# A change to a kernel

A Trainium2 kernel in raw Bass. Each change is traced through the code before it is run; then its result is given, and at the end why.

## The inputs

From the reference program:

~~~python
D_MODEL = 1024
BATCH = 1
SEQ = 512
DEPTH = 1
CTX_LEN = 256
GRID_W = 64
N_MIXERS = 3
ALPHA = (2 * DEPTH) ** 0.25
BETA = (8 * DEPTH) ** -0.25
LN_EPS = 1e-6
RMS_EPS = 1e-6
N_MOD = 6
FFN_HIDDEN = -(-8 * D_MODEL // (3 * 256)) * 256
POOL_WINDOWS = (2, 4, 8, 16)
N_POOL_GROUPS = len(POOL_WINDOWS)
POOL_GROUP_DIM = D_MODEL // N_POOL_GROUPS
HGRN_HEAD_DIM = 128
HGRN_HEADS = D_MODEL // HGRN_HEAD_DIM
HGRN_CHUNK = 64
NA_HEAD_DIM = 64
NA_HEADS = D_MODEL // NA_HEAD_DIM
NA_ROWS = 8
NA_COLS = 16
NA_QBLOCK = 16
NA_KBAND = 32
N_POOL_LAYERS = len(range(0, DEPTH, N_MIXERS))
N_HGRN_LAYERS = len(range(1, DEPTH, N_MIXERS))
N_NA_LAYERS = len(range(2, DEPTH, N_MIXERS))
DEPTH_2 = 2
N_MIXERS_2 = 2
N_MLA_LAYERS = (DEPTH_2 + 1) // N_MIXERS_2
N_HYENA_LAYERS = DEPTH_2 // N_MIXERS_2
MLA_HEADS = 8
QK_NOPE_DIM = 128
QK_ROPE_DIM = 64
V_HEAD_DIM = 128
Q_LORA_RANK = 384
KV_LORA_RANK = 256
MLA_IN_DIM = Q_LORA_RANK + KV_LORA_RANK + QK_ROPE_DIM
ROPE_THETA = 10000.0
def setup_inputs(seed=0):
    out = dict(first_inputs(seed))
    for name, value in second_inputs(seed + 1).items():
        if name != "x":
            out[name + "_2"] = value
    return out
def setup_inputs(seed=0):
    import zlib
    import numpy as np
    out = dict(_drawn_inputs(seed))
    spreads = {}
    factors = {'pool_scale': 8.0,
     'mla_g_q_2': 8.0,
     'mla_g_kv_2': 8.0,
     'hy_freq_2': 3.381,
     'ln2_g_2': 2.762,
     'hy_d_bias_2': 2.853,
     'ln2_b_2': 5.025}
    for name, (base, spread) in spreads.items():
        noise = np.random.default_rng([zlib.crc32(name.encode()), seed]).standard_normal(out[name].shape)
        drawn = base * np.exp(spread * noise) if base else spread * noise
        out[name] = __import__('jax').numpy.asarray(drawn.astype(out[name].dtype))
    for name, factor in factors.items():
        out[name] = (out[name] * factor).astype(out[name].dtype)
    return out
~~~

## The kernel

This version passes the check below. Parts that the changes do not touch are left out, as marked.

~~~python
import math
from contextlib import ExitStack, contextmanager
import numpy as np
import concourse.bass as bass
from concourse import mybir
F32 = mybir.dt.float32
F32R = mybir.dt.float32r
I32 = mybir.dt.int32
ACT = mybir.ActivationFunctionType
ALU = mybir.AluOpType
AX_X = mybir.AxisListType.X
P = 128
T = 512
D = 1024
KD = D // P
FF = 2816
KF = FF // P
CHUNK = 1024
HEADS, NOPE, ROPE, VD = 8, 128, 64, 128
RQ, RKV = 384, 256
KQ, KKV = RQ // P, RKV // P
POOL_WINDOWS = (2, 4, 8, 16)
PAD = 8
HALF = T // 2
# ... lines 25 to 27 left out
HY_EMB, HY_W = 33, 64
SM_SCALE = (NOPE + ROPE) ** -0.5
# ... lines 30 to 33 left out
ROUND = float(1.5 * 2 ** 23)
PI_LOW = 3.1415925
PARAMS = {}
# ... lines 37 to 44 left out
N_PARAMS = _at
N_GROUPS = 2
STREAM = (("pool", 2), ("up_1", 2 * KF), ("down_1", KF), ("mla_in", 6), ("mla_heads", 6 * N_GROUPS),
          ("mla_out", KD), ("up_2", 2 * KF), ("down_2", KF), ("hy_in", 24), ("hy_out", KD),
          ("up_3", 2 * KF), ("down_3", KF))
FIRST_CHUNK = {}
# ... lines 51 to 54 left out
N_CHUNKS = _at
class Val:
    def __init__(self, const, step=0):
        self.const, self.step = const, step
    def __add__(self, n):
        return Val(self.const + n, self.step)
    def __mul__(self, n):
        return Val(self.const * n, self.step * n)
    def half(self):
        assert self.step % 2 == 0
        return Val(self.const // 2, self.step // 2)
    def of(self, loop_index):
        return self.const if not self.step else loop_index * self.step + self.const
class Token:
    def __init__(self, count, val):
        self.count, self.val = count, val
    def before(self):
        assert self.val.step
        return Token(self.count, self.val + -self.val.step)
class Count:
    def __init__(self, handle):
        self.handle, self.val = handle, Val(0)
    def did(self, instruction, by=1):
        instruction.then_inc(self.handle, by)
        self.val = self.val + by
        return Token(self, self.val)
class Program:
    def __init__(self, nc, ctx):
        self.nc, self.ctx, self.index = nc, ctx, None
        self.pe, self.act, self.dve, self.pool = (self.count(n) for n in ("pe", "act", "dve", "pool"))
        self.raw = [self.count("raw_even"), self.count("raw_odd")]
        self.hi_done, self.lo_done = self.count("hi_done"), self.count("lo_done")
        self.used = self.count("chunk_used")
        self.everything = [self.pe, self.act, self.dve, self.pool, *self.raw, self.hi_done, self.lo_done, self.used]
    def count(self, name):
        return Count(self.ctx.enter_context(self.nc.semaphore("s_" + name)))
    def sb(self, ctx, name, shape, dt=F32):
        return ctx.enter_context(self.nc.sbuf_tensor(name, shape, dt))
    def wait(self, engine, *tokens):
        for t in tokens:
            if t is not None:
                engine.wait_ge(t.count.handle, t.val.of(self.index))
    @contextmanager
    def loop(self, n, per, extra=()):
        start = {c: c.val.const for c in self.everything + list(extra)}
        with self.nc.Fori(0, n) as i:
            self.index = i
            for c in start:
                c.val = Val(start[c], per.get(c, 0))
            yield i
        for c, v in start.items():
            assert c.val.const - v == per.get(c, 0), (c.handle, c.val.const - v, per.get(c, 0))
            c.val = Val(v + n * per.get(c, 0))
        self.index = None
def build_program(nc, a, out):
    ctx = ExitStack()
    with ctx:
        p = Program(nc, ctx)
        PE, SC, VE, GP, SP = nc.tensor, nc.scalar, nc.vector, nc.gpsimd, nc.sync
        pe, act, dve, pool, used = p.pe, p.act, p.dve, p.pool, p.used
        wait = p.wait
        X = p.sb(ctx, "x_residual", [P, KD, T])
        AH = p.sb(ctx, "act_hi", [P, KD, T], F32R)
        AL = p.sb(ctx, "act_lo", [P, KD, T], F32R)
        WR = p.sb(ctx, "w_raw", [P, 2, CHUNK])
        WH = p.sb(ctx, "w_hi", [P, 2, CHUNK], F32R)
        WL = p.sb(ctx, "w_lo", [P, 2, CHUNK], F32R)
        PV = p.sb(ctx, "params", [P, N_PARAMS])
        MOD = p.sb(ctx, "mod_x", [P, 48])
        AFF = p.sb(ctx, "affine", [P, 7, 2, KD])
# ... lines 125 to 129 left out
        ps = ctx.enter_context(nc.psum_tensor("ps", [P, 8, 512], F32))
        def par(name, k=0):
            at, n = PARAMS[name]
            assert k < n
            return PV[:, at + k:at + k + 1]
        def par_all(name):
            at, n = PARAMS[name]
            return PV[:, at:at + n]
        def f32(ap):
            return ap.bitcast(F32)
        def tile(buf, k):
            if not isinstance(k, Val) or not k.step:
                return buf[:, k.const if isinstance(k, Val) else k, :]
            return buf[:, bass.ds(k.of(p.index), 1), :].rearrange("p a b -> p (a b)")
        def mm3(o, lh, ll, rh, rl, start, stop, **kw):
            PE.matmul(o, lh, rh, start=start, stop=False, **kw)
            PE.matmul(o, lh, rl, start=False, stop=False, **kw)
            return PE.matmul(o, ll, rh, start=False, stop=stop, **kw)
        stream = a["w_stream"]
        def fetch(c):
            if c.step == 0 and c.const >= N_CHUNKS:
                return
            slot = c.const % 2
            if c.const >= 2:
                wait(SP, Token(p.lo_done, c + -1))
            src = stream[c.const] if not c.step else stream[bass.ds(c.of(p.index), 1)].rearrange("a p n -> (a p) n")
            p.raw[slot].did(SP.dma_start(WR[:, slot, :], src), 16)
        def split(c):
            if c.step == 0 and c.const >= N_CHUNKS:
                return
            slot = c.const % 2
            landed = Token(p.raw[slot], c.half() * 16 + 16)
            if c.const >= 2:
                wait(SC, Token(used, c + -1))
            wait(SC, landed)
            p.hi_done.did(SC.activation(WH[:, slot, :], WR[:, slot, :], ACT.Copy))
            wait(GP, Token(p.hi_done, c + 1))
            p.lo_done.did(GP.tensor_tensor(WL[:, slot, :], WR[:, slot, :], f32(WH[:, slot, :]), ALU.subtract))
        def take(c):
            split(c + 1)
            fetch(c + 2)
            wait(PE, Token(p.lo_done, c + 1))
            slot = c.const % 2
            return (WH[:, slot, :].rearrange("p (b m) -> p b m", m=P),
                    WL[:, slot, :].rearrange("p (b m) -> p b m", m=P))
        def per(chunks, **own):
            rises = {used: chunks, p.hi_done: chunks, p.lo_done: chunks, p.raw[0]: 8 * chunks, p.raw[1]: 8 * chunks}
            rises.update({{"pe": pe, "act": act, "dve": dve, "pool": pool}[k]: v for k, v in own.items()})
            return rises
        s_par, s_x, s_hy, s_con = p.count("params"), p.count("x"), p.count("hyena_small"), p.count("constants")
        got_par = s_par.did(SP.dma_start(PV[:, :], a["params"]), 16)
        VE.memset(ones[:, :], 1.0)
        VE.memset(minus_half[:, :], -0.5)
        made_ones = dve.did(VE.memset(mean_w[:, :], 1.0 / D))
        s1 = ExitStack()
        with s1:
            MR = 6
            MW = p.sb(s1, "mod_ring", [P, MR, CHUNK])
            sc = p.sb(s1, "silu_c", [P, KD])
            zt = p.sb(s1, "positions_features", [HY_EMB, T])
            fw1 = p.sb(s1, "fw1", [HY_EMB, HY_W])
            fws = p.sb(s1, "fw23_bias_freq", [HY_W, 2 * HY_W + 4])
            fwo = p.sb(s1, "fw_out", [HY_W, 2, 2, D])
            fsd = p.sb(s1, "fw_out_sum_diff", [HY_W, 2, 2, D])
            hid = p.sb(s1, "filter_hidden", [HY_W, T])
            red = p.sb(s1, "sin_turns", [HY_W, T])
            decay = p.sb(s1, "decay", [P, 4, D])
            tabr = p.sb(s1, "dft_raw", [P, 16, P])
            tabh = p.sb(s1, "dft_hi", [P, 16, P], F32R)
            tabl = p.sb(s1, "dft_lo", [P, 16, P], F32R)
            flt = p.sb(s1, "filter_taps", [P, 4, T])
            flh = p.sb(s1, "filter_taps_hi", [P, 4, T], F32R)
            fll = p.sb(s1, "filter_taps_lo", [P, 4, T], F32R)
            odd = p.sb(s1, "odd_spectrum", [P, 2, T])
            kspec = X[:, :, :].rearrange("p (f c) t -> p f c t", f=2)
            for dst, name in ((zt, "hy_z"), (fw1, "hy_fw1"), (fws, "hy_small")):
                got_small = s_hy.did(SP.dma_start(dst[:, :], a[name]), 16)
            got_fwo = s_con.did(SP.dma_start(fwo[:, :, :, :], a["hy_fw_out"]), 16)
            got_tab = s_con.did(SP.dma_start(tabr[:, :, :], a["dft_fwd"]), 16)
            got_decay = s_con.did(SP.dma_start(decay[:, :, :], a["decay"]), 16)
            s_spec = p.count("filter_io")
            got_ident = s_spec.did(SP.dma_start(ident[:, :], a["identity"]), 16)
            s_mod = [p.count(f"mod{i}") for i in range(MR)]
            mod_used = p.count("mod_used")
            for i in range(MR):
                s_mod[i].did(SP.dma_start(MW[:, i, :], a["mod_w"][i]), 16)
            wait(SC, got_par)
            got_sc = act.did(SC.activation(sc[:, :], par_all("c"), ACT.Silu))
            def reduce_sin(out_ap, arg, turns, np_):
                t = dve.did(VE.tensor_scalar(turns, arg, INV_2PI, ROUND, ALU.mult, ALU.add))
                wait(VE, t)
                t = dve.did(VE.tensor_scalar(turns, turns, ROUND, None, ALU.subtract))
                for part in (PI2_A, PI2_B, PI2_C):
                    wait(VE, t)
                    t = dve.did(VE.scalar_tensor_tensor(out=arg, in0=turns, scalar=-part, in1=arg,
                                                        op0=ALU.mult, op1=ALU.add))
                wait(VE, t)
                t = dve.did(VE.tensor_scalar(arg, arg, PI_LOW, -PI_LOW, ALU.min, ALU.max))
                if out_ap is None:
                    return t
                wait(SC, t)
                return act.did(SC.activation(out_ap, arg, ACT.Sin))
            wait(PE, got_small)
            mlp = pe.did(PE.matmul(ps[0:HY_W, 0, :], fw1[:, :], zt[:, :], start=True, stop=True))
            for layer in range(3):
                wait(VE, mlp, got_small)
                at = 2 * HY_W
                arg = flt[0:HY_W, 0, :]
                t = dve.did(VE.tensor_scalar(arg, ps[0:HY_W, 0, :], fws[:, at + layer:at + layer + 1],
                                             fws[:, at + 3:at + 4], ALU.add, ALU.mult))
                wait(VE, t)
                h_done = reduce_sin(hid[:, :], arg, red[:, :], HY_W)
                if layer < 2:
                    wait(PE, h_done)
                    mlp = pe.did(PE.matmul(ps[0:HY_W, 0, :], fws[:, layer * HY_W:(layer + 1) * HY_W], hid[:, :],
                                           start=True, stop=True))
            wait(VE, got_decay)
            dve.did(VE.tensor_tensor(fsd[:, 0, :, :], fwo[:, :, 0, :], fwo[:, :, 1, :], ALU.add))
            fsd_done = dve.did(VE.tensor_tensor(fsd[:, 1, :, :], fwo[:, :, 0, :], fwo[:, :, 1, :], ALU.subtract))
            th = dve.did(VE.tensor_copy(tabh[:, :, :], tabr[:, :, :]))
            wait(GP, th)
            tab_done = pool.did(GP.tensor_tensor(tabl[:, :, :], tabr[:, :, :], f32(tabh[:, :, :]), ALU.subtract))
            def mod_chunk(m, slot, landed, first):
                wait(PE, landed)
                if first:
                    wait(PE, got_sc)
                col = ps[:, 7, m:m + 1] if isinstance(m, int) else ps[:, 7, bass.ds(m.of(p.index), 1)]
                for k in range(KD):
                    ins = PE.matmul(col, MW[:, slot, k * P:(k + 1) * P], sc[:, k:k + 1],
                                    start=(k == 0), stop=(k == KD - 1))
                mod_used.did(ins)
            def mod_fetch(m, slot):
                wait(SP, Token(mod_used, m + (1 - MR)))
                s_mod[slot].did(SP.dma_start(MW[:, slot, :], a["mod_w"][bass.ds(m.of(p.index), 1)]
                                             .rearrange("a p n -> (a p) n")), 16)
            wait(PE, h_done, fsd_done)
            wait(VE, got_decay)
            rises = {pe: 4 * (1 + 4), dve: 4 * 12, act: 4 * (4 + 2), s_spec: 64}
            with p.loop(2, rises, extra=[s_spec]) as order:
                stored = Token(s_spec, s_spec.val)
                for n in range(2):
                    for kind in range(2):
                        for q in range(4):
                            fw = fsd[:, kind, bass.ds(order, 1), n * 512:(n + 1) * 512].rearrange("p a b -> p (a b)")
                            ins = PE.matmul(ps[:, q, :], hid[:, q * P:(q + 1) * P], fw, start=True, stop=True)
                        taps = pe.did(ins)
                        wait(VE, taps)
                        tok = []
                        for q in range(4):
                            tok.append(dve.did(VE.tensor_tensor(flt[:, q, :], ps[:, q, :],
                                                                decay[:, q, n * 512:(n + 1) * 512], ALU.mult)))
                        his = []
                        for q in range(4):
                            wait(SC, tok[q])
                            his.append(act.did(SC.activation(flh[:, q, :], flt[:, q, :], ACT.Copy)))
                        for q in range(4):
                            wait(VE, his[q])
                            lo = dve.did(VE.tensor_tensor(fll[:, q, :], flt[:, q, :], f32(flh[:, q, :]), ALU.subtract))
                        wait(PE, lo, tab_done)
                        for f in range(2):
                            if f == 1:
                                wait(PE, butterfly)
                            for parity in range(2):
                                for k in range(2):
                                    b = ((kind * 2 + parity) * 2 + k) * 2 + f
                                    ins = mm3(ps[:, 4 + parity, :], tabh[:, b, :], tabl[:, b, :],
                                              flh[:, 2 * parity + k, :], fll[:, 2 * parity + k, :], k == 0, k == 1)
                                got = pe.did(ins)
                            wait(SC, got)
                            copied = act.did(SC.activation(odd[:, f, :], ps[:, 5, :], ACT.Copy))
                            wait(VE, copied)
                            if kind == 0 and f == 0:
                                wait(VE, stored)
                            dve.did(VE.tensor_tensor(kspec[:, f, 2 * kind, :], ps[:, 4, :], odd[:, f, :], ALU.add))
                            butterfly = dve.did(VE.tensor_tensor(kspec[:, f, 2 * kind + 1, :], ps[:, 4, :],
                                                                 odd[:, f, :], ALU.subtract))
                    wait(SC, butterfly)
                    for f in range(2):
                        dst = a["spectra"][bass.ds(order, 1), n, f].rearrange("a p c t -> (a p) c t")
                        stored = s_spec.did(SC.dma_start(dst, kspec[:, f, :, :]), 16)
            spectra_stored = s_spec.val
            for m in range(MR):
                mod_chunk(m, m, Token(s_mod[m], Val(16)), m == 0)
            with p.loop(48 // MR - 1, {mod_used: MR, **{s: 16 for s in s_mod}}, extra=[mod_used, *s_mod]):
                for slot in range(MR):
                    m = Val(MR + slot, MR)
                    mod_fetch(m, slot)
                    mod_chunk(m, slot, Token(s_mod[slot], Val(32, 16)), False)
            wait(VE, Token(mod_used, mod_used.val))
            mod_done = dve.did(VE.tensor_tensor(MOD[:, :], ps[:, 7, 0:48], par_all("mod_b"), ALU.add))
            wait(SP, Token(s_spec, spectra_stored))
            for k in range(KD):
                got_x = s_x.did(SP.dma_start(X[:, k, :], a["xT"][k * P:(k + 1) * P, :]), 16)
            wait(VE, mod_done)
            SH1, SC1, G1, SH2, SC2, G2 = (MOD[:, 8 * i:8 * i + 8] for i in range(6))
            dve.did(VE.tensor_scalar(AFF[:, 0, 0, :], SC1, 1.0, None, ALU.add))
            t = dve.did(VE.tensor_scalar(AFF[:, 1, 1, :], SC2, 1.0, None, ALU.add))
            wait(VE, t)
            dve.did(VE.tensor_tensor(AFF[:, 1, 0, :], par_all("ln_g0"), AFF[:, 1, 1, :], ALU.mult))
            t = dve.did(VE.tensor_tensor(AFF[:, 1, 1, :], par_all("ln_b0"), AFF[:, 1, 1, :], ALU.mult))
            wait(VE, t)
            dve.did(VE.tensor_tensor(AFF[:, 1, 1, :], AFF[:, 1, 1, :], SH2, ALU.add))
            dve.did(VE.tensor_tensor(AFF[:, 0, 1, :], G1, par_all("pool_scale"), ALU.mult))
            for row, (g, b), alpha in ((2, ("ln_g0", "ln_b0"), ALPHA_1), (3, ("ln_g1", "ln_b1"), ALPHA_2),
# ... lines 334 to 337 left out
            stage1_dve = aff_done
        def layer_norm(tag, arrived, mean_by_sum, eps, to_a, keep, last=False):
            st = ExitStack()
            with st:
                sq = p.sb(st, f"{tag}_squares", [P, 2, T])
                val = p.sb(st, f"{tag}_values", [P, 2, T])
                settle(SC, VE)
                if mean_by_sum is not None:
                    wait(PE, arrived[-1], made_ones)
                    ins = PE.matmul(ps[:, 0, :], mean_w[:, :], mean_by_sum, start=True, stop=True)
                else:
                    for k in range(KD):
                        wait(PE, arrived[k])
                        ins = PE.matmul(ps[:, 0, :], mean_w[:, :], X[:, k, :], start=(k == 0), stop=(k == KD - 1))
                mean = pe.did(ins)
                wait(VE, mean)
                summed = [None] * KD
                for k in range(KD):
                    centred = dve.did(VE.tensor_tensor(X[:, k, :], X[:, k, :], ps[:, 0, :], ALU.subtract))
                    wait(SC, centred, summed[k - 2] if k >= 2 else None)
                    squared = act.did(SC.activation(sq[:, k % 2, :], X[:, k, :], ACT.Square))
                    wait(PE, squared)
                    for q in range(4):
                        ins = PE.matmul(ps[:, 1, q:q + 1], sq[:, k % 2, q * P:(q + 1) * P], ones[:, 0:1],
                                        start=(k == 0 and q == 0), stop=(k == KD - 1), skip_group_check=True)
                    summed[k] = pe.did(ins)
                wait(VE, summed[-1])
                t = dve.did(VE.tensor_scalar(stat[:, 0, :], ps[:, 1, 0:4], 1.0 / D, eps, ALU.mult, ALU.add))
                wait(GP, t)
                t = pool.did(GP.tensor_tensor(stat[:, 1, :], stat[:, 0, :], minus_half[:, :], ALU.pow))
                wait(PE, t)
                for q in range(4):
                    ins = PE.matmul(ps[:, 2, q * P:(q + 1) * P], stat[:, 1, q:q + 1].broadcast_to([P, P]),
                                    ident[:, :], start=True, stop=True, skip_group_check=True)
                rstd = pe.did(ins)
                wait(VE, rstd)
                ready, lows = [], []
                gain, bias = to_a if to_a is not None else (None, None)
                keep_g, keep_b = keep
                for k in range(KD):
# ... lines 378 to 384 left out
                    hi = act.did(SC.activation(AH[:, k, :], X[:, k, :], ACT.Identity,
                                               scale=gain[:, k:k + 1], bias=bias[:, k:k + 1]))
                    wait(VE, normed, lows[k - 2] if k >= 2 else None)
                    value = dve.did(VE.tensor_scalar(val[:, k % 2, :], X[:, k, :], gain[:, k:k + 1],
                                                     bias[:, k:k + 1], ALU.mult, ALU.add))
# ... lines 390 to 406 left out
        def settle(*engines):
            for engine in engines:
                wait(engine, *(Token(c, c.val) for c in (pe, act, dve, pool)))
        def conv3(dst, bank, taps, used_tok, free_tok):
            wait(SC, used_tok, free_tok)
            t = act.did(SC.activation(dst, ps[:, bank, :], ACT.Copy, scale=taps[1]))
            wait(VE, t)
            t = dve.did(VE.scalar_tensor_tensor(out=dst[:, 1:T], in0=ps[:, bank, 0:T - 1], scalar=taps[0],
                                                in1=dst[:, 1:T], op0=ALU.mult, op1=ALU.add))
            wait(VE, t)
            return dve.did(VE.scalar_tensor_tensor(out=dst[:, 0:T - 1], in0=ps[:, bank, 1:T], scalar=taps[2],
                                                   in1=dst[:, 0:T - 1], op0=ALU.mult, op1=ALU.add))
        def split_act(dst_hi, dst_lo, src, ready, hi_by=None):
            wait(VE, ready)
            hi = dve.did(VE.tensor_copy(dst_hi, src))
            wait(VE, hi)
            return dve.did(VE.tensor_tensor(dst_lo, src, f32(dst_hi), ALU.subtract))
        def column(name, k):
            at, n = PARAMS[name]
            if isinstance(k, Val) and k.step:
                return PV[:, bass.ds((k + at).of(p.index), 1)]
            k = k.const if isinstance(k, Val) else k
            return PV[:, at + k:at + k + 1]
        def ffn(tag, up, down, conv, a_ready, gate_col):
            st = ExitStack()
            with st:
                HH = p.sb(st, f"{tag}_hidden_hi", [P, KF, T], F32R)
                HL = p.sb(st, f"{tag}_hidden_lo", [P, KF, T], F32R)
                CA = p.sb(st, f"{tag}_value", [P, 2, T])
                CG = p.sb(st, f"{tag}_gate", [P, 2, T])
                HF = p.sb(st, f"{tag}_hidden", [P, 2, T])
                base_c = FIRST_CHUNK[up]
                settle(VE, SC)
                def multiply(c, bank, free, tiles):
                    wh, wl = take(c)
                    wait(PE, *free)
                    for k in range(KD):
                        if tiles is not None:
                            wait(PE, tiles[k])
                        ins = mm3(ps[:, bank, :], wh[:, k, :], wl[:, k, :], AH[:, k, :], AL[:, k, :],
                                  k == 0, k == KD - 1)
                    return used.did(ins)
                def finish_first(j, u, done, free):
                    if conv is None:
                        wait(SC, done, free)
                        return act.did(SC.activation(CG[:, u, :], ps[:, 2 * u, :], ACT.Silu))
                    return conv3(CA[:, u, :], 2 * u, [column(conv, j * 3 + s) for s in range(3)], done, free)
                def finish_second(j, u, first, done):
                    if conv is None:
                        wait(VE, first, done)
                        h = dve.did(VE.tensor_tensor(HF[:, u, :], CG[:, u, :], ps[:, 2 * u + 1, :], ALU.mult))
                        freed = h
# ... lines 459 to 467 left out
                def step(c, j, u, free_first, free_second, tiles, pend):
                    d0 = multiply(c, 2 * u, free_first, tiles)
                    fin = finish_second(*pend) if pend is not None else None
                    d1 = multiply(c + 1, 2 * u + 1, free_second, None)
                    f = finish_first(j, u, d0, free_first[-1] if free_first else None)
                    return (j, u, f, d1), fin
# ... lines 474 to 477 left out
                def moved(tok, step_):
                    return Token(tok.count, Val(tok.val.const, step_[tok.count]))
# ... lines 480 to 490 left out
                def ended(tok):
                    return Token(tok.count, Val(tok.val.const + n * tok.val.step))
                finish_second(Val(KF - 1), 1, ended(a1[2]), ended(a1[3]))
                hidden_done = Token(dve, dve.val)
                base_d = FIRST_CHUNK[down]
                def down_chunk(c, k, first, last_):
                    wh, wl = take(c)
                    for m in range(KD):
                        ins = mm3(ps[:, m, :], wh[:, m, :], wl[:, m, :], tile(HH, k), tile(HL, k), first, last_)
                        if last_:
                            banks.append(pe.did(ins))
                    return ins
                banks = []
                wait(PE, hidden_done)
                used.did(down_chunk(Val(base_d), 0, True, False))
                used.did(down_chunk(Val(base_d + 1), 1, False, False))
                with p.loop(KF // 2 - 2, per(2)):
                    for s in range(2):
                        used.did(down_chunk(Val(base_d + 2 + s, 2), Val(2 + s, 2), False, False))
                used.did(down_chunk(Val(base_d + KF - 2), KF - 2, False, False))
                last_ins = down_chunk(Val(base_d + KF - 1), KF - 1, False, True)
                wait(PE, banks[-1])
                used.did(PE.nop())
                arrived = []
                for m in range(KD):
                    wait(VE, banks[m])
                    factor = gate_col[:, m:m + 1] if gate_col is not None else 1.0
                    arrived.append(dve.did(VE.scalar_tensor_tensor(out=X[:, m, :], in0=ps[:, m, :], scalar=factor,
                                                                   in1=X[:, m, :], op0=ALU.mult, op1=ALU.add)))
                return arrived
        def out_linear(tag, layer, rh, rl, tiles, st):
            acc = p.sb(st, f"{tag}_sum", [P, T])
            base = FIRST_CHUNK[layer]
            def one(c, m, s, first):
                wh, wl = take(c)
                out_bank = tile(ps, m)
                for k in range(KD):
                    if first:
                        wait(PE, tiles[k])
                    ins = mm3(out_bank, wh[:, k, :], wl[:, k, :], rh[:, k, :], rl[:, k, :], k == 0, k == KD - 1)
                done = used.did(ins)
                wait(VE, done)
                t = dve.did(VE.tensor_tensor(tile(X, m), tile(X, m), out_bank, ALU.add))
                wait(VE, t)
                if first:
                    return dve.did(VE.tensor_copy(acc[:, :], tile(X, m)))
                return dve.did(VE.tensor_tensor(acc[:, :], acc[:, :], tile(X, m), ALU.add))
            one(Val(base), Val(0), 0, True)
            one(Val(base + 1), Val(1), 1, False)
            with p.loop(KD // 2 - 1, per(2, dve=4)):
                for s in range(2):
                    t = one(Val(base + 2 + s, 2), Val(2 + s, 2), s, False)
            return [Token(dve, dve.val)], acc[:, :]
        fetch(Val(0))
        fetch(Val(1))
        split(Val(0))
        s2 = ExitStack()
        with s2:
            hx = p.sb(s2, "pool_in", [P, 2, T + 2 * PAD])
            wa = p.sb(s2, "pool_sum_a", [P, T + 2 * PAD])
            wb = p.sb(s2, "pool_sum_b", [P, T + 2 * PAD])
            icnt = p.sb(s2, "pool_1_over_count", [P, 4, T])
            df = p.sb(s2, "pool_diff", [P, 2, T])
            settle(SP, VE, SC)
            wait(SP, Token(mod_used, mod_used.val))
            wait(VE, Token(mod_used, mod_used.val))
            got_cnt = s_con.did(SP.dma_start(icnt[:, :, :], a["inv_count"]), 16)
            t = dve.did(VE.memset(hx[:, :, :], 0.0))
            wait(VE, got_x, got_cnt, stage1_dve, t)
            wait(SC, stage1_dve, got_x)
            lows = []
            scaled = []
            diff_read = [None, None]
            L = T + 2 * PAD
            for g, w in enumerate(POOL_WINDOWS):
                for half in range(2):
                    k = 2 * g + half
                    slot = k % 2
                    x_in = hx[:, slot, PAD:PAD + T]
                    t = dve.did(VE.tensor_scalar(x_in, X[:, k, :], AFF[:, 0, 0, k:k + 1], MOD[:, k:k + 1],
                                                 ALU.mult, ALU.add))
                    wait(SC, t)
                    scaled.append(act.did(SC.activation(X[:, k, :], X[:, k, :], ACT.Copy, scale=ALPHA_1)))
                    src, dsts = hx[:, slot, :], (wa, wb)
                    reach, width, at = 0, 2, 0
                    lo, hi = 1, 0
                    low_edge, high_edge = 1, L
                    while True:
                        dst = dsts[at % 2]
                        wait(VE, t)
                        t = dve.did(VE.tensor_tensor(dst[:, low_edge:high_edge],
                                                     src[:, low_edge - lo:high_edge - lo],
                                                     src[:, low_edge + hi:high_edge + hi], ALU.add))
                        if width == w:
                            break
# ... lines 586 to 592 left out
                    wait(VE, t)
                    t = dve.did(VE.tensor_tensor(df[:, slot, :], df[:, slot, :], x_in, ALU.subtract))
                    lows.append(split_act(AH[:, k, :], AL[:, k, :], df[:, slot, :], t))
            arrived = []
            for cc in range(2):
                wh, wl = take(Val(cc))
                banks = []
                for g2 in range(2):
                    g = 2 * cc + g2
                    wait(PE, lows[2 * g + 1])
                    for m in range(2):
                        for k in range(2):
                            b = (g2 * 2 + m) * 2 + k
                            ins = mm3(ps[:, 2 * g + m, :], wh[:, b, :], wl[:, b, :], AH[:, 2 * g + k, :],
                                      AL[:, 2 * g + k, :], k == 0, k == 1)
                done = used.did(ins)
                wait(VE, done)
                for m in range(4 * cc, 4 * cc + 4):
                    wait(VE, scaled[m])
                    arrived.append(dve.did(VE.scalar_tensor_tensor(out=X[:, m, :], in0=ps[:, m, :],
                                                                   scalar=AFF[:, 0, 1, m:m + 1], in1=X[:, m, :],
                                                                   op0=ALU.mult, op1=ALU.add)))
        ready = layer_norm("n0", arrived, None, EPS_1, (AFF[:, 1, 0, :], AFF[:, 1, 1, :]),
                           (AFF[:, 2, 0, :], AFF[:, 2, 1, :]))
# ... lines 617 to 620 left out
        with s4:
            OH = p.sb(s4, "heads_hi", [P, HEADS, T], F32R)
            OL = p.sb(s4, "heads_lo", [P, HEADS, T], F32R)
# ... lines 624 to 636 left out
            with s4a:
                LAT = p.sb(s4a, "latents", [P, 6, T])
# ... lines 639 to 702 left out
                def rotate(bank_swap, src, tmp, dst_hi, dst_lo, ready_tok):
                    wait(PE, ready_tok, got_rope)
                    t1 = pe.did(PE.matmul(ps[:, bank_swap, :], swap[:, :], src, start=True, stop=True))
                    wait(VE, t1, signed)
                    t2 = dve.did(VE.tensor_tensor(tmp, sinv[:, :], ps[:, bank_swap, :], ALU.mult))
                    wait(VE, t1, cosine)
                    t3 = dve.did(VE.tensor_tensor(src, src, cosv[:, :], ALU.mult))
                    wait(VE, t2, t3)
                    t4 = dve.did(VE.tensor_tensor(src, src, tmp, ALU.add))
                    return split_act(dst_hi, dst_lo, src, t4)
# ... lines 713 to 715 left out
            QH = p.sb(s4, "q_hi", [P, 6, T], F32R)
            QL = p.sb(s4, "q_lo", [P, 6, T], F32R)
            KH = p.sb(s4, "k_hi", [P, 4, T], F32R)
            KL = p.sb(s4, "k_lo", [P, 4, T], F32R)
            VH = p.sb(s4, "v_hi", [P, 4, T], F32R)
            VL = p.sb(s4, "v_lo", [P, 4, T], F32R)
            PB = p.sb(s4, "probabilities", [P, 2, T])
            PTH = p.sb(s4, "probs_t_hi", [P, 4, T], F32R)
            PTL = p.sb(s4, "probs_t_lo", [P, 4, T], F32R)
            sm = p.sb(s4, "softmax_stats", [P, 4, 4])
# ... lines 726 to 851 left out
        with s5:
            U = p.sb(s5, "hy_branches", [P, 24, T])
            YH = p.sb(s5, "hy_product_hi", [P, 2, 4, T], F32R)
            YL = p.sb(s5, "hy_product_lo", [P, 2, 4, T], F32R)
            FH = p.sb(s5, "dft_fwd_hi", [P, 16, P], F32R)
            FL = p.sb(s5, "dft_fwd_lo", [P, 16, P], F32R)
            IH = p.sb(s5, "dft_inv_hi", [P, 8, HALF], F32R)
            IL = p.sb(s5, "dft_inv_lo", [P, 8, HALF], F32R)
            KS = p.sb(s5, "hy_filter", [P, 4, T])
# ... lines 861 to 869 left out
            def branch(c, m, u, prev, tiles):
                wh, wl = take(c)
                wait(PE, prev)
                for k in range(KD):
                    if tiles is not None:
                        wait(PE, tiles[k])
                    ins = mm3(ps[:, u, :], wh[:, k, :], wl[:, k, :], AH[:, k, :], AL[:, k, :], k == 0, k == KD - 1)
                done = used.did(ins)
                return conv3(tile(U, m), u, [column("hy_short", m * 3 + s) for s in range(3)], done, None)
# ... lines 879 to 893 left out
            def conv_half(order, n, z_ready):
# ... lines 895 to 909 left out
                for f in range(2):
                    wait(SP, mult_done, tabs_done, Token(s_spec, Val(s_spec.val.const)))
                    ks = s_ks.did(SP.dma_start(KS[:, :, :], a["spectra"][order, n, f]), 16)
                    for kind in range(2):
# ... lines 914 to 920 left out
                    S = lambda i: X[:, i, :]
# ... lines 922 to 1004 left out
        wait(SP, stored)
        wait(SP, Token(s_xs, s_xs.val))
def time_order():
    return np.concatenate([np.arange(0, T, 2), np.arange(1, T, 2)])
def shape_constants():
    f32 = np.float32
    order = time_order()
# ... lines 1012 to 1014 left out
    for kind, fn in enumerate((np.cos, np.sin)):
        for parity in range(2):
# ... lines 1017 to 1037 left out
    rope = np.stack([np.tile(inv_freq, 4), np.tile(np.repeat([-1.0, 1.0], ROPE // 2), 2)], 1).astype(f32)
# ... lines 1039 to 1047 left out
def columns(v):
    return np.asarray(v).reshape(-1, P).T
def by_output_tile(w):
    k, m = w.shape
    return w.reshape(k // P, P, m // P, P).transpose(2, 1, 0, 3).reshape(m // P, P, k)
def weight_stream(i):
    parts = []
    pw = i["pool_w"][0].reshape(2, 2, 2, P, 2, P)
    parts.append(pw.transpose(0, 3, 1, 4, 2, 5).reshape(2, P, CHUNK))
    w = by_output_tile(i["ffn_w_in"][0])
    parts.append(w.reshape(2, KF, P, CHUNK).transpose(1, 0, 2, 3).reshape(2 * KF, P, CHUNK))
    parts.append(i["ffn_w_out"][0].reshape(KF, P, D))
    w = i["mla_w_in_2"][0]
    parts.append(by_output_tile(np.concatenate([w, w[:, RQ + RKV:]], axis=1)))
    uq = i["mla_w_uq_2"][0].reshape(KQ, P, HEADS, NOPE + ROPE)
    ukv = i["mla_w_ukv_2"][0].reshape(KKV, P, HEADS, NOPE + VD)
    for g in range(N_GROUPS):
        hs = slice(4 * g, 4 * g + 4)
        nope = uq[:, :, hs, :NOPE].reshape(KQ, P, 2, 2, P).transpose(2, 1, 3, 0, 4).reshape(2, P, 2 * KQ * P)
        rope = uq[:, :, hs, NOPE:].reshape(KQ, P, 2, P).transpose(2, 1, 0, 3).reshape(2, P, KQ * P)
        for part in (nope, rope):
            padded = np.zeros((2, P, CHUNK), part.dtype)
            padded[:, :, :part.shape[2]] = part
            parts.append(padded)
        parts.append(ukv[:, :, hs, :NOPE].transpose(1, 2, 0, 3).reshape(1, P, CHUNK))
        parts.append(ukv[:, :, hs, NOPE:].transpose(1, 0, 2, 3).reshape(1, P, CHUNK))
    parts.append(by_output_tile(i["mla_w_o_2"][0]))
    def conv_ffn(layer):
        w = by_output_tile(i["ffn_w_up_2"][layer])
        parts.append(w.reshape(2, KF, P, CHUNK).transpose(1, 0, 2, 3).reshape(2 * KF, P, CHUNK))
        parts.append(i["ffn_w_down_2"][layer].reshape(KF, P, D))
    conv_ffn(0)
    parts.append(by_output_tile(i["hy_w_in_2"][0]))
    parts.append(by_output_tile(i["hy_w_o_2"][0]))
    conv_ffn(1)
    out = np.concatenate(parts, axis=0)
    assert out.shape == (N_CHUNKS, P, CHUNK), out.shape
    return out
def taps(w):
    return w.reshape(3, -1, P).transpose(2, 1, 0).reshape(P, -1)
def lay_out(i):
    cols = {
# ... lines 1090 to 1092 left out
        "pool_scale": columns(i["pool_scale"][0]), "g_q": columns(i["mla_g_q_2"][0]),
        "g_kv": columns(i["mla_g_kv_2"][0]), "hy_short": taps(i["hy_w_short_2"][0]),
        "hy_d": columns(i["hy_d_bias_2"][0]), "conv0": taps(i["ffn_w_conv_2"][0]),
        "conv1": taps(i["ffn_w_conv_2"][1]),
    }
    for layer in range(2):
        for key, name in (("a", "ln1"), ("f", "ln2")):
            cols[f"{key}_g{layer}"] = columns(i[f"{name}_g_2"][layer])
            cols[f"{key}_b{layer}"] = columns(i[f"{name}_b_2"][layer])
    arrays = {
        "params": np.ascontiguousarray(np.concatenate([cols[n] for n in PARAMS], axis=1)),
        "xT": np.ascontiguousarray(i["x"][0].T),
        "mod_w": np.ascontiguousarray(by_output_tile(i["mod_w"][0])),
        "w_stream": weight_stream(i),
        "positions": np.ascontiguousarray(i["positions_2"]),
        "hy_fw1": np.ascontiguousarray(i["hy_fw1_2"][0]),
        "hy_small": np.ascontiguousarray(np.concatenate(
            [i["hy_fw2_2"][0], i["hy_fw3_2"][0]] +
            [i[n][0][:, None] for n in ("hy_fb1_2", "hy_fb2_2", "hy_fb3_2", "hy_freq_2")], axis=1)),
        "hy_fw_out": np.ascontiguousarray(i["hy_fw_out_2"][0].reshape(HY_W, 2, 2, D)),
    }
    arrays.update(shape_constants())
    return arrays
def kernel(**inputs):
    import concourse.bacc as bacc
    from concourse.bass_utils import run_bass_kernel_spmd
    arrays = lay_out({k: np.asarray(v) for k, v in inputs.items()})
    nc = bacc.Bacc("TRN2", target_bir_lowering=False, num_devices=1)
    aps = {n: nc.dram_tensor(f"in_{n}", v.shape, mybir.dt.from_np(v.dtype), kind="ExternalInput").ap()
           for n, v in arrays.items()}
    aps["spectra"] = nc.dram_tensor("spectra", (2, 2, 2, P, 4, T), F32, kind="Internal").ap()
    aps["x_spill"] = nc.dram_tensor("x_spill", (KD, P, T), F32, kind="Internal").ap()
    out = nc.dram_tensor("out_x", (D, T), F32, kind="ExternalOutput").ap()
    build_program(nc, aps, out)
    result = run_bass_kernel_spmd(nc, [{f"in_{n}": v for n, v in arrays.items()}], core_ids=[0])
    return np.ascontiguousarray(result.results[0]["out_x"].T)[None]
~~~

## The check

Each version is built for the chip and then run in the instruction-level simulator with its race detector on. The run must end, and the outputs must be finite and agree with the reference within bounds. A version can fail by a data race, a semaphore race, a deadlock, NaN or inf, wrong values, a read of memory that it has not written, or a refusal by the build. The simulator fills memory that was never written with NaN and refuses most reads of bytes that still belong to an earlier tile.

## Change 1, to the kernel above

~~~diff
--- before.py
+++ after.py
@@ -183,13 +183,13 @@
         made_ones = dve.did(VE.memset(mean_w[:, :], 1.0 / D))
         s1 = ExitStack()
         with s1:
-            MR = 6
-            MW = p.sb(s1, "mod_ring", [P, MR, CHUNK])
+            MC = 3
+            MW = p.sb(s1, "mod_ring", [P, 2, MC * CHUNK])
             sc = p.sb(s1, "silu_c", [P, KD])
             zt = p.sb(s1, "positions_features", [HY_EMB, T])
             fw1 = p.sb(s1, "fw1", [HY_EMB, HY_W])
             fws = p.sb(s1, "fw23_bias_freq", [HY_W, 2 * HY_W + 4])
-            fwo = p.sb(s1, "fw_out", [HY_W, 2, 2, D])
+            fwo = X[0:HY_W, :, :].rearrange("p (o d h) t -> p o d (h t)", o=2, d=2)
             fsd = p.sb(s1, "fw_out_sum_diff", [HY_W, 2, 2, D])
             hid = p.sb(s1, "filter_hidden", [HY_W, T])
             red = p.sb(s1, "sin_turns", [HY_W, T])
@@ -201,18 +201,18 @@
             flh = p.sb(s1, "filter_taps_hi", [P, 4, T], F32R)
             fll = p.sb(s1, "filter_taps_lo", [P, 4, T], F32R)
             odd = p.sb(s1, "odd_spectrum", [P, 2, T])
-            kspec = X[:, :, :].rearrange("p (f c) t -> p f c t", f=2)
+            kspec = p.sb(s1, "filter_spectra", [P, 2, 4, T])
             for dst, name in ((zt, "hy_z"), (fw1, "hy_fw1"), (fws, "hy_small")):
                 got_small = s_hy.did(SP.dma_start(dst[:, :], a[name]), 16)
-            got_fwo = s_con.did(SP.dma_start(fwo[:, :, :, :], a["hy_fw_out"]), 16)
+            got_fwo = s_con.did(SP.dma_start(fwo, a["hy_fw_out"]), 16)
             got_tab = s_con.did(SP.dma_start(tabr[:, :, :], a["dft_fwd"]), 16)
             got_decay = s_con.did(SP.dma_start(decay[:, :, :], a["decay"]), 16)
             s_spec = p.count("filter_io")
             got_ident = s_spec.did(SP.dma_start(ident[:, :], a["identity"]), 16)
-            s_mod = [p.count(f"mod{i}") for i in range(MR)]
+            s_mod = [p.count(f"mod{i}") for i in range(2)]
             mod_used = p.count("mod_used")
-            for i in range(MR):
-                s_mod[i].did(SP.dma_start(MW[:, i, :], a["mod_w"][i]), 16)
+            for _ in range(2):
+                mod_used.did(PE.nop())
             wait(SC, got_par)
             got_sc = act.did(SC.activation(sc[:, :], par_all("c"), ACT.Silu))
             def reduce_sin(out_ap, arg, turns, np_):
@@ -244,32 +244,36 @@
                     mlp = pe.did(PE.matmul(ps[0:HY_W, 0, :], fws[:, layer * HY_W:(layer + 1) * HY_W], hid[:, :],
                                            start=True, stop=True))
             wait(VE, got_decay)
-            dve.did(VE.tensor_tensor(fsd[:, 0, :, :], fwo[:, :, 0, :], fwo[:, :, 1, :], ALU.add))
-            fsd_done = dve.did(VE.tensor_tensor(fsd[:, 1, :, :], fwo[:, :, 0, :], fwo[:, :, 1, :], ALU.subtract))
+            dve.did(VE.tensor_tensor(fsd[:, 0, :, :], fwo[:, :, 0], fwo[:, :, 1], ALU.add))
+            fsd_done = dve.did(VE.tensor_tensor(fsd[:, 1, :, :], fwo[:, :, 0], fwo[:, :, 1], ALU.subtract))
             th = dve.did(VE.tensor_copy(tabh[:, :, :], tabr[:, :, :]))
             wait(GP, th)
             tab_done = pool.did(GP.tensor_tensor(tabl[:, :, :], tabr[:, :, :], f32(tabh[:, :, :]), ALU.subtract))
-            def mod_chunk(m, slot, landed, first):
-                wait(PE, landed)
-                if first:
-                    wait(PE, got_sc)
-                col = ps[:, 7, m:m + 1] if isinstance(m, int) else ps[:, 7, bass.ds(m.of(p.index), 1)]
-                for k in range(KD):
-                    ins = PE.matmul(col, MW[:, slot, k * P:(k + 1) * P], sc[:, k:k + 1],
-                                    start=(k == 0), stop=(k == KD - 1))
+            def modulate(transfer, slot):
+                wait(SP, Token(mod_used, transfer + 1))
+                s_mod[slot].did(SP.dma_start(MW[:, slot, :], a["mod_w"][bass.ds(transfer.of(p.index), 1)]
+                                             .rearrange("a p n -> (a p) n")), 16)
+                wait(PE, Token(s_mod[slot], s_mod[slot].val))
+                for i in range(MC):
+                    col = ps[:, 7, bass.ds((transfer * MC + i).of(p.index), 1)]
+                    for k in range(KD):
+                        ins = PE.matmul(col, MW[:, slot, (i * KD + k) * P:(i * KD + k + 1) * P], sc[:, k:k + 1],
+                                        start=(k == 0), stop=(k == KD - 1))
                 mod_used.did(ins)
-            def mod_fetch(m, slot):
-                wait(SP, Token(mod_used, m + (1 - MR)))
-                s_mod[slot].did(SP.dma_start(MW[:, slot, :], a["mod_w"][bass.ds(m.of(p.index), 1)]
-                                             .rearrange("a p n -> (a p) n")), 16)
-            wait(PE, h_done, fsd_done)
+            wait(PE, got_sc, h_done, fsd_done)
             wait(VE, got_decay)
-            rises = {pe: 4 * (1 + 4), dve: 4 * 12, act: 4 * (4 + 2), s_spec: 64}
-            with p.loop(2, rises, extra=[s_spec]) as order:
+            rises = {pe: 4 * (1 + 4), dve: 4 * 12, act: 4 * (4 + 2), s_spec: 64, mod_used: 8,
+                     s_mod[0]: 64, s_mod[1]: 64}
+            butterfly = fsd_done
+            with p.loop(2, rises, extra=[s_spec, mod_used, *s_mod]) as order:
                 stored = Token(s_spec, s_spec.val)
+                butterfly = Token(dve, dve.val)
                 for n in range(2):
                     for kind in range(2):
+                        unit = 2 * n + kind
                         for q in range(4):
+                            if q == 3:
+                                wait(PE, butterfly)
                             fw = fsd[:, kind, bass.ds(order, 1), n * 512:(n + 1) * 512].rearrange("p a b -> p (a b)")
                             ins = PE.matmul(ps[:, q, :], hid[:, q * P:(q + 1) * P], fw, start=True, stop=True)
                         taps = pe.did(ins)
@@ -285,39 +289,35 @@
                         for q in range(4):
                             wait(VE, his[q])
                             lo = dve.did(VE.tensor_tensor(fll[:, q, :], flt[:, q, :], f32(flh[:, q, :]), ALU.subtract))
+                        for slot in range(2):
+                            modulate(Val(2 * unit + slot, 8), slot)
                         wait(PE, lo, tab_done)
-                        for f in range(2):
-                            if f == 1:
-                                wait(PE, butterfly)
+                        copied = []
+                        for f, banks in enumerate(((4, 5), (6, 3))):
                             for parity in range(2):
                                 for k in range(2):
                                     b = ((kind * 2 + parity) * 2 + k) * 2 + f
-                                    ins = mm3(ps[:, 4 + parity, :], tabh[:, b, :], tabl[:, b, :],
+                                    ins = mm3(ps[:, banks[parity], :], tabh[:, b, :], tabl[:, b, :],
                                               flh[:, 2 * parity + k, :], fll[:, 2 * parity + k, :], k == 0, k == 1)
                                 got = pe.did(ins)
                             wait(SC, got)
-                            copied = act.did(SC.activation(odd[:, f, :], ps[:, 5, :], ACT.Copy))
-                            wait(VE, copied)
+                            copied.append(act.did(SC.activation(odd[:, f, :], ps[:, banks[1], :], ACT.Copy)))
+                        for f, banks in enumerate(((4, 5), (6, 3))):
+                            wait(VE, copied[f])
                             if kind == 0 and f == 0:
                                 wait(VE, stored)
-                            dve.did(VE.tensor_tensor(kspec[:, f, 2 * kind, :], ps[:, 4, :], odd[:, f, :], ALU.add))
-                            butterfly = dve.did(VE.tensor_tensor(kspec[:, f, 2 * kind + 1, :], ps[:, 4, :],
+                            dve.did(VE.tensor_tensor(kspec[:, f, 2 * kind, :], ps[:, banks[0], :], odd[:, f, :],
+                                                     ALU.add))
+                            butterfly = dve.did(VE.tensor_tensor(kspec[:, f, 2 * kind + 1, :], ps[:, banks[0], :],
                                                                  odd[:, f, :], ALU.subtract))
                     wait(SC, butterfly)
                     for f in range(2):
                         dst = a["spectra"][bass.ds(order, 1), n, f].rearrange("a p c t -> (a p) c t")
                         stored = s_spec.did(SC.dma_start(dst, kspec[:, f, :, :]), 16)
             spectra_stored = s_spec.val
-            for m in range(MR):
-                mod_chunk(m, m, Token(s_mod[m], Val(16)), m == 0)
-            with p.loop(48 // MR - 1, {mod_used: MR, **{s: 16 for s in s_mod}}, extra=[mod_used, *s_mod]):
-                for slot in range(MR):
-                    m = Val(MR + slot, MR)
-                    mod_fetch(m, slot)
-                    mod_chunk(m, slot, Token(s_mod[slot], Val(32, 16)), False)
             wait(VE, Token(mod_used, mod_used.val))
             mod_done = dve.did(VE.tensor_tensor(MOD[:, :], ps[:, 7, 0:48], par_all("mod_b"), ALU.add))
-            wait(SP, Token(s_spec, spectra_stored))
+            wait(SP, fsd_done)
             for k in range(KD):
                 got_x = s_x.did(SP.dma_start(X[:, k, :], a["xT"][k * P:(k + 1) * P, :]), 16)
             wait(VE, mod_done)
@@ -1102,7 +1102,8 @@
     arrays = {
         "params": np.ascontiguousarray(np.concatenate([cols[n] for n in PARAMS], axis=1)),
         "xT": np.ascontiguousarray(i["x"][0].T),
-        "mod_w": np.ascontiguousarray(by_output_tile(i["mod_w"][0])),
+        "mod_w": np.ascontiguousarray(by_output_tile(i["mod_w"][0]).reshape(-1, 3, P, CHUNK)
+                                      .transpose(0, 2, 1, 3).reshape(-1, P, 3 * CHUNK)),
         "w_stream": weight_stream(i),
         "positions": np.ascontiguousarray(i["positions_2"]),
         "hy_fw1": np.ascontiguousarray(i["hy_fw1_2"][0]),
~~~

### Trace

1. Hunks in order.
- `mod_ring` becomes `[P, 2, 3*CHUNK]`; `fwo` becomes a view of X on partitions 0–63.
- `kspec` leaves X for a new s1 tensor `filter_spectra`; `s_mod` shrinks to two counts; two PE nops seed `mod_used`.
- `fsd` indexing follows the new `fwo` view.
- `modulate` replaces `mod_chunk` and `mod_fetch`; loop rises gain `mod_used` and `s_mod`; `butterfly` guards tap bank 3.
- Spectrum banks become (4,5) and (6,3); both copies precede the butterflies.
- The trailing modulation loop goes; SP's wait before loading X becomes `fsd_done`.
- `mod_w` is packed three chunks per row.

2. Space. MW stays 2·3·4 KiB = 24 KiB. The removed `fwo` was 2·2·1024·4 = 16 KiB per partition; the new `kspec` is 2·4·512·4 = 16 KiB. The s1 total is unchanged to the byte.

3. Is the `fwo` view legal and written before use? X[0:64] has 8·512 elements per row. With o=2, d=2, h=2 it becomes [64,2,2,1024], matching `hy_fw_out`. `fwo[:, :, 0]` is [64,2,1024], matching `fsd[:, 0, :, :]`. All later dims stay inside the partition. `wait(VE, got_decay)` needs s_con at 48, the full sum of the fwo, table and decay transfers, so the bytes have landed. Both VE inputs start at partition 0.

4. Who may overwrite that view? Only the `xT` loads. SP does `wait(SP, fsd_done)`, which follows both VE reads. `kspec` no longer uses X, so the old spectra wait is not needed for X itself. That closes X, but not the new `kspec` bytes; see step 10.

5. Ring values. The nops put `mod_used` at 2. Transfer 0 waits for 1, transfer 1 for 2, transfer 2 for 3, which needs transfer 0's last matmul. Transfer 9 (order 1, unit 0, slot 1) waits for 10 = 2 + 8, so transfers 0–7 are done, the last on that slot being 7. Transfer 15 waits for 16, so transfers 0–13 are done; 13 was the previous slot-1 user. Could a nop's early increment fake completion? The Trainium skill's PSUM page warns that a nop's increment fires without the engine finishing. Here both nops come before any matmul and signal empty slots; all later increments sit on matmuls, which complete in order.

6. Landing counts. `modulate` calls `did` first, then PE waits on the slot's updated value: 16, 32, 48, 64 in trip 0, 80 to 128 in trip 1. Only one transfer per slot is in flight, since SP's wait needs the previous user's matmuls, which waited for that landing. The rises, 8 and 64, match 4 units of two transfers. End value 18 is what VE and later SP wait for.

7. Shapes and columns. `by_output_tile` gives (48, P, 1024); the reshape gives 16 rows of [P, 3072]. Columns are 3·transfer + i: 0–2 first, 24 at transfer 8, 47 last. The operand slice is (8i+k)·128, ending at 3072. `sc` is ready through `got_sc` in the wait before the loop. Bank 7 has no other user in the loop. Each column's eight matmuls finish before the next start flag; a start clears bits, not data, so earlier columns survive.

8. Banks in a unit. Taps use 0–3, and VE reads them into `flt`. PE waits for `lo`, which follows those reads, before the f=1 group overwrites bank 3. SC copies bank 5, then 3, each after `got`. Next unit: taps 0–2 touch banks already drained; `if q == 3: wait(PE, butterfly)` covers SC's read of 3, because the butterfly waited for `copied[1]`. The same wait precedes the next writes of 4, 5 and 6. At a trip start `Token(dve, dve.val)` names the whole preceding VE count, including trip 0's last butterfly, so the back edge is guarded too.

9. Other reuse and progress. `odd[:, f]` is rewritten by SC after `tok`, which follows the previous butterflies in VE's count. `flh` and `fll` follow `taps`, later than the earlier spectrum matmuls. `dve` stays 12, `act` 6 and `pe` 5 per unit. Is there a cycle? PE waits for VE's previous butterflies; VE for SC's copies; SC for PE matmuls already issued. SP needs only earlier `mod_used`. VE's `stored` waits concern stores that SC has already issued, or, the first of them, the identity load that SP has already issued. None points forward.

10. Does `kspec` outlive its stores? The final stores, order 1 and n=1, are issued by SC. The removed `wait(SP, Token(s_spec, spectra_stored))` was the wait behind them, and `settle` waits only for pe, act, dve and pool. s1 then closes, so overlap matters. If allocation is stack-like, `kspec` lies about 114.8 KiB above the start of s1: MW 24, zt 2, fw1 and fws 0.8, fsd 16, hid and red 4, decay 16, tables 24, taps 24, odd 4. s2 takes about 20 KiB, the printed `layer_norm` call 8 KiB, and ffn 44+44+12 = 100 KiB, all below it.

11. Later scopes. In s5, `KS` spans about 112 to 120 KiB and could overlap, but `conv_half` makes SP wait on `Token(s_spec, Val(s_spec.val.const))` before each KS load. The printed s4 tensors total roughly 108 KiB; further ones are left out, as are some of s5's. An unordered overlap there cannot be shown from the printed lines. The DRAM spectra read is covered by that same s_spec wait.

12. Within the loop, kspec reuse is closed: VE waits for `stored` at kind 0, f 0 before overwriting, with s_spec at 16 on entry and rising 32 per n, always the full sum issued so far.

13. Weighing: ring, banks, counts and shapes close. The riskiest new access is the last DMA reads of `kspec` after s1 closes; the printed small scopes lie below its bytes and `KS` is guarded by the s_spec wait. A race against an unseen tensor remains possible, ahead of any other fault. The forecast is a pass.

Verdict before the run: it passes the check (chance of passing: 66 in 100).

### Result

The version failed with a data race.

~~~text
RaceCondition: Single-core race (core 0)
WRITE(softmax_stats) without proper synchronization with prior op READ(filter_spectra) that updates s_filter_io to 128, but this WRITE only waited on s_filter_io >= 112. The prior op is SDMA packets on HWDGE queue of Activation (qActDynamicHW) engines 0,1,2,3,4,5,6,7,8,9,10,11,12,13,14,15 (#6 on engine 0).
Prior Instruction I-1000 : ACT DMACopy out=[dt.float32@spectra_set:R[Activation_tmp_998][[2048, 128], [1, 2048]], R64[Activation_bcreg1_lo:Activation_bcreg1_hi]] in=[dt.float32@filter_spectra_set:[[4096, 128], [1, 2048]], R64[Activation_bcreg1_lo:Activation_bcreg1_hi]] queue=qActDynamicHW mode=Copy oob_is_err=True cce_op=AluOpType.bypass single_packet=False ant_dge_precooked=True  update:S[s_filter_io]+=16
Current Instruction I-3273 : DVE TensorReduce wait:S[s_pe]>=R[DVE_tmp_3270] out=[dt.float32@softmax_stats_set:[[16, 128], [1, 1]]] in=[dt.float32@ps_set:[[4096, 128], [1, 512]]] op=AluOpType.max axis=AxisListType.X  update:S[s_dve]++1
~~~

## Trying a fix

The message puts the DVE write of `softmax_stats` against an Activation queue DMA that reads `filter_spectra`. `s_filter_io` stands at 16 after the identity load and rises 32 per `n`: 48, 80, 112, 144. The read that raises it to 128 is therefore the f=0 store of order 1, n=1; the 112 is DVE's last `wait(VE, stored)`. Step 10 names the removed `spectra_stored` wait but places only small scopes below `kspec`; the s4 tensor `sm` reaches its bytes. The new line `wait(SP, fsd_done)` suits X, yet `kspec` now dies with s1, and `settle` does not count `s_spec`. A repair needs the full 144 waited for before later tensors' writes reach those bytes. Placed on VE before `mod_done`, the wait passes through the dve count to every later scope and leaves the X loads free.

~~~diff
--- before.py
+++ after.py
@@ -317,4 +317,5 @@
             spectra_stored = s_spec.val
             wait(VE, Token(mod_used, mod_used.val))
+            wait(VE, Token(s_spec, spectra_stored))
             mod_done = dve.did(VE.tensor_tensor(MOD[:, :], ps[:, 7, 0:48], par_all("mod_b"), ALU.add))
             wait(SP, fsd_done)
~~~

VE waits for 144 before `mod_done`, so its own later writes follow both final reads of `kspec`. SP, SC and VE settle on dve in s2, which carries the order to the other writers. SC issues those stores after a butterfly that VE has already run, so no cycle arises. No count, rise or space total changes. The left-out lines could still hold a second fault that this race hid, but the printed ring, banks and landing counts close. Chance of passing: 91 in 100.

The patched version passed the check.

The run confirms that VE's wait for the full `spectra_stored` value orders the final reads before later writers; it was not run on a chip. The patch cures the fault and keeps the earlier X loads. It gives up overlap between those stores and `mod_done` with VE's work behind it. The wait could also stand after s1, beside the `mod_used` wait that opens s2.

## Why change 1 failed

Bytes that a DMA reads may be rewritten by a compute engine only once it is ordered behind that DMA's completion, which here takes the full completion count. The Trainium skill's DMA page says the completion semaphore is the ordering an author has, so the hazard is real. Before the change SP waited for that count ahead of the X loads, and `wait(VE, got_x, ...)` carried it to VE. Whether a chip would be harmed is unclear (not run): many instructions separate the pair, so the store has likely finished.

The trace in hindsight. Steps 10 and 11 stopped short, and step 13's forecast was wrong. Step 10 found the removed wait and noted that "`settle` waits only for pe, act, dve and pool". It then let placement close the matter: s2, the printed `layer_norm` call and ffn end below `kspec`.

Step 11 added the printed s4 tensors to about 108 KiB, with `softmax_stats` at the top, against `kspec` starting near 114.8 KiB, and treated the gap as unproven overlap. Under 7 KiB remained, while `rotate` already names `swap`, `sinv` and `cosv`, whose places were never counted.

Step 12's counts, 16 on entry and 32 per n, were not carried to the two stores behind VE's last wait. The guard step 11 quotes, in `conv_half`, is an SP wait before loading `KS` and orders nothing for VE in s4. Step 13 ranked this race first yet forecast a pass. The patched version makes the order independent of where later tensors fall.

To carry over. When a buffer that a DMA reads is moved into a scope that closes, or a wait on that DMA's semaphore is removed, compare the final count with the highest value each later writer of those bytes has waited for, directly or through another engine, before relying on where later tensors fall.
